# A change to a kernel

A Trainium2 kernel in raw Bass. Each change is traced through the code before it is run; then its result is given, and at the end why.

## The inputs

From the reference program:

~~~python
D_MODEL = 2048
BATCH = 1
SEQ = 256
DEPTH = 1
ATTN_WIDTH = D_MODEL // 2
CONV_WIDTH = D_MODEL - ATTN_WIDTH
D_MIX = ATTN_WIDTH + CONV_WIDTH
DIFF_HEAD_DIM = 64
N_DIFF_HEADS = ATTN_WIDTH // (2 * DIFF_HEAD_DIM)
CONV_KERNEL = 31
Q_BLOCK = 128
PEER_HEADS = 8
PEER_KEYS = 128
N_EXPERTS = PEER_KEYS * PEER_KEYS
PEER_TOPK = 16
PEER_KEY_DIM = 256
PEER_TOK_BLOCK = 64
EPS = 1e-6
IN_COLS = 3 * ATTN_WIDTH + 2 * CONV_WIDTH
kernel_name = "hybrid_diffattn_conformer_peer_block"
_drawn_inputs = setup_inputs
def setup_inputs(seed: int = 0) -> dict:
    key = jax.random.key(seed)
    ks = jax.random.split(key, 24)
    D = D_MODEL
    f32 = jnp.float32
    nrm = lambda k, shape, s: jax.random.normal(k, shape, f32) * s
    gain = lambda k, shape: 1.0 + nrm(k, shape, 0.05)
    return {
        "x": nrm(ks[0], (BATCH, SEQ, D), 1.0),
        "c": nrm(ks[1], (BATCH, D), 1.0),
        "w_ada": nrm(ks[2], (DEPTH, D, 6 * D), 0.2 * D ** -0.5),
        "b_ada": nrm(ks[3], (DEPTH, 6 * D), 0.01),
        "g_pre_mix": gain(ks[4], (DEPTH, D)),
        "g_post_mix": gain(ks[5], (DEPTH, D)),
        "g_pre_ffn": gain(ks[6], (DEPTH, D)),
        "g_post_ffn": gain(ks[7], (DEPTH, D)),
        "w_in": nrm(ks[8], (DEPTH, D, IN_COLS), D ** -0.5),
        "lambda_q1": nrm(ks[9], (DEPTH, DIFF_HEAD_DIM), 0.1),
        "lambda_k1": nrm(ks[10], (DEPTH, DIFF_HEAD_DIM), 0.1),
        "lambda_q2": nrm(ks[11], (DEPTH, DIFF_HEAD_DIM), 0.1),
        "lambda_k2": nrm(ks[12], (DEPTH, DIFF_HEAD_DIM), 0.1),
        "g_subln": gain(ks[13], (DEPTH, 2 * DIFF_HEAD_DIM)),
        "conv_w": nrm(ks[14], (DEPTH, CONV_KERNEL, CONV_WIDTH), CONV_KERNEL ** -0.5),
        "conv_b": nrm(ks[15], (DEPTH, CONV_WIDTH), 0.01),
        "conv_ln_g": gain(ks[16], (DEPTH, CONV_WIDTH)),
        "conv_ln_b": nrm(ks[17], (DEPTH, CONV_WIDTH), 0.01),
        "w_out": nrm(ks[18], (DEPTH, D_MIX, D), D_MIX ** -0.5),
        "peer_wq": nrm(ks[19], (DEPTH, D, PEER_HEADS * PEER_KEY_DIM), D ** -0.5),
        "peer_k1": nrm(ks[20], (DEPTH, PEER_KEYS, PEER_KEY_DIM // 2), (PEER_KEY_DIM // 2) ** -0.5),
        "peer_k2": nrm(ks[21], (DEPTH, PEER_KEYS, PEER_KEY_DIM // 2), (PEER_KEY_DIM // 2) ** -0.5),
        "peer_u": nrm(ks[22], (DEPTH, N_EXPERTS, D), D ** -0.5),
        "peer_v": nrm(ks[23], (DEPTH, N_EXPERTS, D), (PEER_HEADS * PEER_TOPK) ** -0.5),
    }
def setup_inputs(seed=0):
    import zlib
    import numpy as np
    out = dict(_drawn_inputs(seed))
    spreads = {}
    factors = {'g_pre_mix': 3.672,
     'g_post_mix': 4.355,
     'g_post_ffn': 8.0,
     'lambda_q1': 8.0,
     'lambda_k1': 8.0,
     'lambda_k2': 31.777,
     'g_subln': 5.113,
     'conv_b': 8.0,
     'conv_ln_g': 5.733,
     'conv_ln_b': 8.0,
     'lambda_q2': 2.778}
    for name, (base, spread) in spreads.items():
        noise = np.random.default_rng([zlib.crc32(name.encode()), seed]).standard_normal(out[name].shape)
        drawn = base * np.exp(spread * noise) if base else spread * noise
        out[name] = __import__('jax').numpy.asarray(drawn.astype(out[name].dtype))
    for name, factor in factors.items():
        out[name] = (out[name] * factor).astype(out[name].dtype)
    return out
~~~

## The kernel

This version passes the check below. Parts that the changes do not touch are left out, as marked.

~~~python
from contextlib import ExitStack
import math
import concourse.bass as bass
from concourse import mybir
P = 128
D = 2048
T = 256
KC = D // P
HEADS = 8
HEAD_DIM = 64
TAPS = 31
PAD = TAPS - 1
CONV_CHUNKS = 8
PEER_HEADS = 8
KEYS = 128
TOPK = 16
EPS = 1e-6
LAMBDA_INIT = 0.8 - 0.6 * math.exp(-0.3 * 0)
SCALE = 1.0 / math.sqrt(HEAD_DIM)
SLOPES = [2.0 ** (-8.0 * (h + 1.0) / HEADS) for h in range(HEADS)]
FAR = 1e30
LOWEST = -3e38
RAW = 4
WIDE = 8
UNIT = 1024
UCH = UNIT // P
IN_BLOCKS = 40
BLOCKS = D // P
EXPERT_BLOCKS = KEYS
EARLY = 2 * 2 * PEER_HEADS
def at(i, step, first):
    return first if i is None else i * step + first
STEPS = {"w": 1, "p": 2, "a": 1}
class Phase:
    def __init__(self, before, n, pattern, group=None, row=0, ring=RAW):
        assert len(pattern) % ring == 0
        self.ring, self.before = ring, before
        self.landings = before.landings_end if before else [0] * WIDE
        self.landings_end = [k + (n * len(pattern) // ring if place < ring else 0)
                             for place, k in enumerate(self.landings)]
        self.n, self.pattern, self.group, self.row = n, pattern, group, row
        self.u = before.u_end if before else 0
        self.first = {k: before.end[k] if before else 0 for k in "wpa"}
        self.per = len(pattern)
        self.each = {k: pattern.count(k) for k in "wpa"}
        self.u_end = self.u + n * self.per
        self.end = {k: self.first[k] + n * self.each[k] for k in "wpa"}
        self.s, self.s_per, self.s_end = (x["w"] + x["p"] for x in (self.first, self.each, self.end))
        self.block = self.s // 2
    def nth(self, j):
        same = "a" if self.pattern[j] == "a" else "wp"
        return sum(k in same for k in self.pattern[:j])
    def landed(self, j, i):
        return at(i, 16 * (self.per // self.ring), 16 * (self.landings[j % self.ring] + j // self.ring + 1))
    def user_before(self, j):
        if j >= self.ring:
            return self, 0, j - self.ring
        ph = self.before
        while ph and j >= ph.ring:
            ph = ph.before
        return ph and (ph, ph.n - 1, ph.per - ph.ring + j)
    def halves(self, n):
        places = [j for j, k in enumerate(self.pattern) if k != "a"]
        return places[2 * n:2 * n + 2]
    def done(self, j, i):
        kind = self.pattern[j]
        n = STEPS[kind]
        return at(i, n * self.each[kind], n * (self.first[kind] + self.pattern[:j].count(kind) + 1))
PH_SHIFT = Phase(None, KC // 4, "aaaaaaaa", 0, ring=WIDE)
PH_SCALE = Phase(PH_SHIFT, KC // 4, "aaaaaaaa", 1, ring=WIDE)
PH_GLU = Phase(PH_SCALE, BLOCKS // 4, "ppaappaa", 2, ring=WIDE)
PH_CONV = Phase(PH_GLU, BLOCKS // 4, "ppaappaa", 2, PH_GLU.n * 2, WIDE)
PH_QKV = Phase(PH_CONV, (IN_BLOCKS - BLOCKS) // 6, 2 * "ppappapp", 3, ring=WIDE)
PH_ATT = Phase(PH_QKV, (KC - 2 * PH_QKV.n) // 2, "aaaa", 3, PH_QKV.n * 2)
PH_OUT = Phase(PH_ATT, BLOCKS // 2, "wwaawwaa", 4)
PH_WQ = Phase(PH_OUT, BLOCKS // 4, "wwwwwwww")
PH_EARLY = Phase(PH_WQ, EARLY // 2, "pppp")
PH_GATE = Phase(PH_EARLY, KC // 2, "wwawwawwawwa", 5)
PH_UP = Phase(PH_GATE, (EXPERT_BLOCKS - EARLY) // 4 - PH_GATE.n, "wwwwwwww")
PH_DOWN = Phase(PH_UP, EXPERT_BLOCKS // 4, "wwwwwwww")
ATT_UNITS = (0, 3, 6, 8, 10, 12, 14, 16, 16)
PHASES = [PH_SHIFT, PH_SCALE, PH_GLU, PH_CONV, PH_QKV, PH_ATT, PH_OUT, PH_WQ, PH_EARLY, PH_GATE, PH_UP, PH_DOWN]
B_UP = PH_EARLY.block
B_END = B_UP + EXPERT_BLOCKS
# ... lines 85 to 87 left out
ALU = mybir.AluOpType
ACT = mybir.ActivationFunctionType
AXX = mybir.AxisListType.X
def build_block(nc, x, c, w_ada, b_ada, g_vecs, w_in, lambdas, g_subln, conv_w, conv_vecs,
                w_out, peer_wq, peer_keys, peer_u, peer_v, out):
    with ExitStack() as ctx:
        def sb(name, shape, dt=F32):
            return ctx.enter_context(nc.sbuf_tensor(name, shape, dt))
        def sem(name):
            return ctx.enter_context(nc.semaphore(name))
# ... lines 98 to 100 left out
        def region(start, *shape):
            n = int(math.prod(shape))
            v = big[:, start:start + n]
            if len(shape) == 2:
                v = v.rearrange("p (a b) -> p a b", b=shape[1])
            if len(shape) == 3:
                v = v.rearrange("p (a b c) -> p a b c", b=shape[1], c=shape[2])
            return v
# ... lines 109 to 111 left out
        convT = region(8192, CONV_CHUNKS, T)
        conv_sq = region(10240, CONV_CHUNKS, T)
# ... lines 114 to 164 left out
        mod = sb("mod", [P, 6, KC])
        gv = sb("gv", [P, 4, KC])
# ... lines 167 to 171 left out
        def four_rows(v):
            return v.rearrange("p (t k) -> p t k", k=P)
# ... lines 174 to 183 left out
        ps = ctx.enter_context(nc.psum_tensor("ps", [P, 8, 512], F32))
        x_saved = nc.dram_tensor("x_saved", (P, KC * T), F32, kind="Internal").ap()
        landed = [sem(f"landed{j}") for j in range(WIDE)]
        unit_scaled = sem("unit_scaled")
        c_in, x_in, small_in = sem("c_in"), sem("x_in"), sem("small_in")
        hi_ready, lo_ready, split_used, ada_used = (sem("hi_ready"), sem("lo_ready"), sem("split_used"),
                                                    sem("ada_used"))
        lo_pool = sem("lo_pool")
        unit_done = {"w": lo_ready, "p": lo_pool, "a": ada_used}
        gemm_evac = sem("gemm_evac")
        consts, pool = sem("consts"), sem("pool")
        vec, s_first = sem("vec"), sem("s_first")
        sq_ready, ss_ready, var_ready, rs_ready = (sem("sq_ready"), sem("ss_ready"), sem("var_ready"),
                                                   sem("rs_ready"))
        silu_c, mod_sum, mod_ready = sem("silu_c"), sem("mod_sum"), sem("mod_ready")
# ... lines 199 to 204 left out
        conv_stat = sem("conv_stat")
        conv_sq_ready, z_ready, y_ready = sem("conv_sq_ready"), sem("z_ready"), sem("y_ready")
# ... lines 207 to 220 left out
        ada = w_ada.rearrange("(k p) n -> k p n", p=P)
        N_SMALL = 6
        block = ctx.enter_context(nc.Block())
        def low_part(engine, ph, j, i):
            s = ph.s + ph.nth(j)
            engine.wait_ge(hi_ready, at(i, ph.s_per, s + 1))
            steps = STEPS[ph.pattern[j]]
            for n in range(steps):
                part = slice(n * UNIT // steps, (n + 1) * UNIT // steps)
                engine.tensor_tensor(w_lo[:, s % 2, part], ring[j % ph.ring][:, part], w_hi[:, s % 2, part].bitcast(F32),
                                     ALU.subtract).then_inc(unit_done[ph.pattern[j]], 1)
        @block.sync
        def _(sp):
            def slot_free(ph, j, i):
                if i is None:
                    if not ph.user_before(j):
                        return
                    before, it, place = ph.user_before(j)
                    count = before.done(place, it)
                elif j >= ph.ring:
                    before, place, count = ph, j - ph.ring, ph.done(j - ph.ring, i)
                else:
                    before, place = ph, j - ph.ring + ph.per
                    steps = STEPS[ph.pattern[place]] * ph.each[ph.pattern[place]]
                    count = at(i, steps, ph.done(place, None) - steps)
                sp.wait_ge(unit_done[before.pattern[place]], count)
            def bring(ph, i, w, block0=0):
                for j, kind in enumerate(ph.pattern):
                    nth = ph.nth(j)
                    slot_free(ph, j, i)
                    per, src = (ph.each["a"], ada) if kind == "a" else (ph.s_per, w)
                    half = slice((nth % 2) * UNIT, (nth % 2 + 1) * UNIT)
                    if kind == "a":
                        half = slice(ph.group * D + half.start, ph.group * D + half.stop)
                    row = nth // 2 + (ph.row if kind == "a" else block0)
                    if i is None:
                        src = src[row, :, half]
                    else:
                        src = src[bass.ds(i * (per // 2) + row, 1), :, half].rearrange("o p n -> (o p) n")
                    if ph is PH_GATE and i is None and j in (2, 3):
                        sp.wait_ge(oh_used, T // 4)
                    sp.dma_start(ring[j % ph.ring], src).then_inc(landed[j % ph.ring], 16)
            for ph, w, block0 in ((PH_SHIFT, None, 0), (PH_SCALE, None, 0), (PH_GLU, w_in, 0),
                                  (PH_CONV, w_in, PH_CONV.block), (PH_QKV, w_in, BLOCKS), (PH_ATT, None, 0), (PH_OUT, w_out, 0),
# ... lines 265 to 280 left out
        def _(gp):
# ... lines 282 to 300 left out
            gp.affine_select(out=head_row, in_=head_row, compare_op=ALU.not_equal, fill=1.0, base=0,
                             pattern=[[-1, HEADS], [0, P]], channel_multiplier=1).then_inc(consts, 1)
            gp.affine_select(out=head_col, in_=head_col, compare_op=ALU.not_equal, fill=1.0, base=0,
                             pattern=[[1, HEADS], [-1, HEADS]], channel_multiplier=0).then_inc(consts, 1)
            gp.memset(upad[:, :, 0:PAD], 0.0).then_inc(consts, 1)
            def low_parts(ph, start=0):
                with gp.Fori(start, ph.n) as i:
                    for j, kind in enumerate(ph.pattern):
                        if kind == "p":
                            low_part(gp, ph, j, i)
            def last_quarter(dst, norm, done):
                last = slice(KC - 4, KC)
                gp.wait_ge(rs_ready, norm)
                gp.tensor_tensor(mixT[:, last, :], mixT[:, last, :], rs[:, None, :].to_broadcast([P, 4, T]),
                                 ALU.mult).then_inc(pool, 1)
                gp.wait_ge(pool, 6 if norm == 2 else 7)
                gp.tensor_tensor(dst[:, last, :], mixT[:, last, :], xT[:, last, :], ALU.add).then_inc(done, 1)
            def low_of_activations(n_made, n_hi):
                for kc in range(KC):
                    gp.wait_ge(h_made, n_made + kc + 1)
                    gp.wait_ge(h_hi, n_hi + kc + 1)
                    gp.tensor_tensor(a_lo[:, kc, :], h_full[:, kc, :], a_hi[:, kc, :].bitcast(F32), ALU.subtract)\
                        .then_inc(h_ready, 1)
# ... lines 324 to 327 left out
                if PH_GLU.pattern[j] == "p":
                    low_part(gp, PH_GLU, j, None)
            low_parts(PH_GLU, 1)
            low_parts(PH_CONV)
            low_parts(PH_QKV)
            for k in range(PH_ATT.n * PH_ATT.per):
                half = slice((k % 2) * UNIT, (k % 2 + 1) * UNIT)
                gp.wait_ge(unit_scaled, k + 1)
                gp.wait_ge(ada_used, PH_ATT.first["a"] + k - 1)
                gp.tensor_tensor(acc_odd[:, half], acc_odd[:, half], ring[k % PH_ATT.ring], ALU.add)\
                    .then_inc(ada_used, 1)
            gp.wait_ge(gemm_evac, PH_WQ.block)
            last_quarter(xT, 2, x2_pool)
            low_of_activations(KC, KC + 8)
            low_parts(PH_EARLY)
            def gated(i, j):
                gp.wait_ge(oh_ready, at(i, 4, j + 1))
                gp.tensor_tensor(oh2[j][:, 1:4, :], oh2[j][:, 1:4, :],
                                 sel_T[:, 2, bass.ds(at(i, 16, 4 * j + 1), 3)].unsqueeze(2)
                                 .to_broadcast([P, 3, P]), ALU.mult).then_inc(gated_pool, 1)
            def meet_early(i, j):
                gp.wait_ge(w_evac, at(i, 4, j + 1))
                dst = routed_by_token[:, bass.ds(at(i, 16, 4 * j), 4), 0:EARLY]
                gp.tensor_tensor(dst, dst, early_w[:, j % 2], ALU.mult).then_inc(w_early, 1)
            gp.wait_ge(selT_copied, 1)
            for j in range(4):
# ... lines 354 to 366 left out
        def _(act):
            act.dma_start(cT[:, :], c).then_inc(c_in, 16)
            act.dma_start(mod_b[:, :], b_ada).then_inc(small_in, 16)
            act.dma_start(gv[:, :, :], g_vecs).then_inc(small_in, 16)
            act.dma_start(gsub[:, :], g_subln).then_inc(small_in, 16)
            act.dma_start(conv_wt, conv_w).then_inc(small_in, 16)
# ... lines 373 to 377 left out
            act.wait_ge(x_in, 16)
            act.activation(squares, xT, ACT.Square).then_inc(sq_ready, 1)
            act.wait_ge(lam_dots, 2)
            act.activation(lam_exp, lam_sum, ACT.Exp).then_inc(lam_e, 1)
            def root(n):
                act.wait_ge(var_ready, n)
                act.activation(rs, rs, ACT.Sqrt).then_inc(rs_ready, 1)
            def modulated(shift, n):
                for kc in range(KC):
                    act.wait_ge(t_ready, n + kc + 1)
                    act.activation(a_hi[:, kc, :], hT[:, kc, :], ACT.Identity, bias=mod[:, shift, kc:kc + 1])\
                        .then_inc(h_hi, 1)
            def hi(ph, j, i):
                s = ph.s + ph.nth(j)
                act.wait_ge(landed[j % ph.ring], ph.landed(j, i))
                if s >= 2 or i is not None:
                    act.wait_ge(split_used, at(i, ph.s_per, s - 1))
                act.activation(w_hi[:, s % 2, :], ring[j % ph.ring], ACT.Copy).then_inc(hi_ready, 1)
            def chunk(buf, b0, i, per):
                if i is None:
                    return buf[:, b0, :]
                return buf[:, bass.ds(i * per + b0, 1), :].rearrange("p o t -> p (o t)")
            def whole(b0, i, per):
                act.wait_ge(split_used, at(i, 2 * per, 2 * b0 + 2))
            def evac(buf, first_block):
                def put(b0, i, per):
                    whole(b0, i, per)
                    act.activation(chunk(buf, b0 - first_block, i, per), ps[:, b0 % 2, 0:T], ACT.Copy)\
                        .then_inc(gemm_evac, 1)
                return put
            def split_and_put(ph, i, put, first=False, skip=0):
                for j, kind in enumerate(ph.pattern[skip:], skip):
                    if kind != "a":
                        hi(ph, j, i)
                        if ph.nth(j) % 2 and not (first and ph.nth(j) == 1):
                            put(ph.block + ph.nth(j) // 2 - 1, i, ph.s_per // 2)
            def run(ph, put, start=0, first=False):
                if first:
                    split_and_put(ph, None, put, True)
                    start = 1
                with act.Fori(start, ph.n) as i:
                    split_and_put(ph, i, put)
            to_proj = evac(proj, 0)
            def to_glu(b0, i, per):
                if b0 % 2 == 0:
                    to_proj(b0, i, per)
                    return
                whole(b0, i, per)
                act.activation(chunk(proj, b0, i, per), ps[:, b0 % 2, 0:T], ACT.Sigmoid).then_inc(gemm_evac, 1)
# ... lines 427 to 439 left out
            def exps(h):
                act.wait_ge(neg_max, h + 1)
                for m in range(2):
                    for qb, (a, b) in enumerate(((0, 128), (128, 384))):
                        done = act.activation(probs[:, h % 2, m, a:b], probs[:, h % 2, m, a:b], ACT.Exp,
                                              bias=mx[h % 2][:, 2 * m + qb:2 * m + qb + 1], scale=SCALE,
                                              accum_out=sums[h % 2][:, 2 * m + qb:2 * m + qb + 1])
                done.then_inc(exp_done, 1)
            exps(0)
            exps(1)
            for h in range(HEADS):
# ... lines 451 to 458 left out
                for k in range(ATT_UNITS[h], ATT_UNITS[h + 1]):
                    j, i = k % PH_ATT.per, k // PH_ATT.per
                    kc = PH_ATT.row + k // 2
                    act.wait_ge(landed[j % PH_ATT.ring], PH_ATT.landed(j, i))
                    act.activation(ring[j % PH_ATT.ring], ring[j % PH_ATT.ring], ACT.Copy, scale=cT[:, kc:kc + 1])\
                        .then_inc(unit_scaled, 1)
                act.wait_ge(o_copied, h + 1)
                act.activation(o_sq[:, h, :], oT[:, h, :], ACT.Square).then_inc(o_sq_ready, 1)
                if h == 2:
                    act.wait_ge(conv_stat, 1)
                    act.activation(conv_sq, convT, ACT.Square).then_inc(conv_sq_ready, 1)
                if h == 5:
                    act.wait_ge(conv_var, 1)
                    act.activation(stat[:, 1, :], stat[:, 1, :], ACT.Sqrt).then_inc(conv_rs, 1)
                if h == 6:
                    act.wait_ge(conv_n, 1)
                    for ch in range(CONV_CHUNKS):
                        act.activation(convT[:, ch, :], convT[:, ch, :], ACT.Silu, bias=conv_v[:, 2, ch:ch + 1],
                                       scale=conv_v[:, 1, ch:ch + 1]).then_inc(z_ready, 1)
            for n in range(4):
                act.wait_ge(z_ready, 2 * n + 2)
                act.activation(a_hi[:, 2 * n:2 * n + 2, :], convT[:, 2 * n:2 * n + 2, :], ACT.Copy).then_inc(h_hi, 1)
            act.wait_ge(o_var, 1)
            act.activation(o_rs[0:HEADS, :], o_rs[0:HEADS, :], ACT.Sqrt).then_inc(o_root, 1)
            for j in range(2):
                hi(PH_OUT, j, None)
# ... lines 485 to 490 left out
            def mix_out(b0, i, per):
                whole(b0, i, per)
                b = b0 - PH_OUT.block
                gate = mod[:, 2, bass.ds(at(i, per, b), 1)]
                act.activation(chunk(mixT, b, i, per), ps[:, b0 % 2, 0:T], ACT.Copy, scale=gate)\
                    .then_inc(gemm_evac, 1)
                act.activation(chunk(squares, b, i, per), ps[:, b0 % 2, 0:T], ACT.Square).then_inc(sq_ready, 1)
            act.wait_ge(mod_ready, 2)
            act.wait_ge(h_ready, KC + 8)
            for j in range(2, PH_OUT.per):
# ... lines 501 to 528 left out
            def gelu_stays(b0, i, per):
                whole(b0, i, per)
                act.activation(chunk(routed_v, b0 - B_UP, i, per), ps[:, b0 % 2, 0:T], ACT.Gelu)\
                    .then_inc(gemm_evac, 1)
# ... lines 533 to 540 left out
            def gated(i, j):
                act.wait_ge(oh_ready, at(i, 4, j + 1))
                act.activation(oh2[j][:, 0, :], oh2[j][:, 0, :], ACT.Copy,
                               scale=sel_T[:, 2, bass.ds(at(i, 16, 4 * j), 1)]).then_inc(gated_act, 1)
            def put_weights(i, j):
                act.wait_ge(oh_used, at(i, 4, j + 1))
                bank = ps[:, 2 + j % 4, :].rearrange("p (a b) -> p a b", a=4)
                act.activation(routed_by_token[:, bass.ds(at(i, 16, 4 * j), 4), EARLY:], bank[:, :, EARLY:], ACT.Copy)
                if i is not None or j >= 2:
                    act.wait_ge(w_early, at(i, 4, j - 1))
                act.activation(early_w[:, j % 2], bank[:, :, 0:EARLY], ACT.Copy).then_inc(w_evac, 1)
# ... lines 552 to 562 left out
            def gelu(b0, i, per):
                whole(b0, i, per)
                rel = b0 - PH_GATE.block
                if rel >= 2 or i is not None:
                    act.wait_ge(routed, at(i, per, rel - 1))
                act.activation(gel[:, b0 % 2, :], ps[:, b0 % 2, 0:T], ACT.Gelu).then_inc(gemm_evac, 1)
# ... lines 569 to 573 left out
            def down(i):
                for j in range(PH_DOWN.per):
                    if j % 2 == 0:
                        if i is not None:
                            act.wait_ge(split_used, at(i, PH_DOWN.per, PH_DOWN.s + j + 2 - PH_DOWN.per))
                        act.activation(a_hi[:, j // 2, :], chunk(routed_v, j // 2, i, PH_DOWN.per // 2), ACT.Copy)\
                            .then_inc(at_hi, 1)
                    hi(PH_DOWN, j, i)
# ... lines 582 to 592 left out
        def _(pe):
            def sum_squares(counts, bank=7, order=(0, 1, 2, 3)):
                for n in range(KC):
                    kc = 4 * order[n // 4] + n % 4
                    pe.wait_ge(sq_ready, counts[kc])
                    done = pe.matmul(ps[:, bank, 0:T], ones[:, :], squares[:, kc, :], start=n == 0, stop=n == KC - 1)
                done.then_inc(ss_ready, 1)
            def modulation(group, units):
                acc = (acc_even, acc_odd, acc_even, acc_odd, acc_even, acc_last)[group]
                for dc in range(KC):
                    if dc % UCH == 0:
                        pe.wait_ge(ada_used, units - 1 + dc // UCH)
                    done = pe.matmul(ps[:, 6, group * KC + dc:group * KC + dc + 1], acc[:, dc * P:(dc + 1) * P],
                                     ones[:, 0:1], start=True, stop=True)
                done.then_inc(mod_sum, 1)
            def product(ph, n, i, chunks=None):
                b = ph.block + n
                if b >= 2 or i is not None:
                    pe.wait_ge(gemm_evac, at(i, ph.s_per // 2, b - 1))
                for half in range(2):
                    place = ph.halves(n)[half]
                    steps = STEPS[ph.pattern[place]]
                    for k in range(UCH):
                        kc = half * UCH + k
                        if k * steps % UCH == 0:
                            pe.wait_ge(unit_done[ph.pattern[place]],
                                       ph.done(place, i) - (steps - 1 - k * steps // UCH))
                        if chunks is not None:
# ... lines 621 to 625 left out
            def run(ph, chunks=None, after=None):
                if chunks:
                    for n in range(ph.s_per // 2):
                        product(ph, n, None, chunks if n == 0 else None)
                        if after:
                            after(n, None)
                with pe.Fori(1 if chunks else 0, ph.n) as i:
                    for n in range(ph.s_per // 2):
                        product(ph, n, i)
                        if after:
                            after(n, i)
# ... lines 637 to 644 left out
            def scores(h):
                if h >= 2:
                    pe.wait_ge(s_read, h - 1)
                q, k = proj[:, 16 + h, :], proj[:, 24 + h, :]
                for m in range(2):
                    r = slice(64 * m, 64 * m + 64)
                    bank = 2 + 2 * (h % 2) + m
                    pe.matmul(ps[:, bank, 0:128], q[r, 0:128], k[r, 0:128], start=True, stop=True)
                    done = pe.matmul(ps[:, bank, 128:384], q[r, 128:256], k[r, :], start=True, stop=True)
                done.then_inc(s_ready, 1)
            scores(0)
            scores(1)
            modulation(2, PH_CONV.end["a"])
            for n in range(4):
                if n >= 2:
                    pe.wait_ge(vt_copied, n - 1)
                for j in range(4):
                    done = pe.transpose(ps[:, 7 * (n % 2), j * P:(j + 1) * P],
                                        proj[:, 32 + 2 * n + j // 2, (j % 2) * P:(j % 2 + 1) * P], ident[:, :])
                done.then_inc(vt_ready, 1)
            def over_channels(src, ready):
                pe.wait_ge(*ready)
                for ch in range(CONV_CHUNKS):
                    done = pe.matmul(ps[:, 7, 0:T], ones[:, :], src[:, ch, :], start=ch == 0,
                                     stop=ch == CONV_CHUNKS - 1)
                done.then_inc(ss_ready, 1)
            def head_squares(h):
                pe.wait_ge(o_sq_ready, h + 1)
                return pe.matmul(ps[0:HEADS, 7, 0:T], head_col[:, h, :], o_sq[:, h, :], start=h == 0,
                                 stop=h == HEADS - 1)
            for h in range(HEADS):
                if h + 2 < HEADS:
                    scores(h + 2)
                if h == HEADS - 1:
                    pe.wait_ge(mod_ready, 2)
                    modulation(3, PH_ATT.end["a"])
                pe.wait_ge(a_ready, h + 1)
                pe.wait_ge(vt_copied, 4)
                if h >= 1:
                    pe.wait_ge(aT_copied, h)
                for j in range(3):
                    done = pe.transpose(ps[:, 0, j * P:(j + 1) * P], probs[:, h % 2, 0, j * P:(j + 1) * P],
# ... lines 687 to 703 left out
                if h >= 5:
                    head_squares(h - 1)
            head_squares(HEADS - 1).then_inc(o_ss, 1)
            pe.wait_ge(o_root, 1)
            for h in range(HEADS):
# ... lines 709 to 712 left out
            def mix_sum(b, i):
                pe.wait_ge(sq_ready, at(i, 2, b + 2))
                src = squares[:, b, :] if i is None else \
                    squares[:, bass.ds(i * 2 + b, 1), :].rearrange("p o t -> p (o t)")
                return pe.matmul(ps[:, 7, 0:T], ones[:, :], src, start=i is None and b == 0, stop=False,
                                 skip_group_check=True)
            def behind(n, i):
                if n or i is not None:
                    mix_sum(n - 1, i)
            y_chunks = [KC + kc // 2 + 1 for kc in range(KC)]
            run(PH_OUT, chunks=y_chunks, after=behind)
            modulation(4, PH_OUT.end["a"])
            mix_sum(BLOCKS - 1, None).then_inc(ss_ready, 1)
            sum_squares([KC + 2 + (0, 1, 3, 2)[kc // 4] for kc in range(KC)], order=(0, 1, 3, 2))
            run(PH_WQ, chunks=[KC + 9 + kc for kc in range(KC)])
            pe.wait_ge(gemm_evac, B_UP)
# ... lines 729 to 748 left out
            def weights(i, j):
                pe.wait_ge(gated_act, at(i, 4, j + 1))
                pe.wait_ge(gated_pool, at(i, 4, j + 1))
                if i is not None:
                    pe.wait_ge(w_evac, at(i, 4, j - 3))
                for t in range(4):
                    done = pe.matmul(ps[:, 2 + j, t * P:(t + 1) * P], oh2[j][:, t, :], oh1[j][:, t, :],
                                     start=True, stop=True)
                done.then_inc(oh_used, 1)
# ... lines 758 to 766 left out
            def down(i):
                for j in range(PH_DOWN.per):
                    blk = j // 2
                    if j % 2 == 0:
                        pe.wait_ge(at_lo, at(i, PH_DOWN.per // 2, blk + 1))
                    pe.wait_ge(lo_ready, PH_DOWN.done(j, i))
                    for k in range(UCH):
                        dt = (j % 2) * UCH + k
# ... lines 775 to 780 left out
            pe.wait_ge(gemm_evac, B_END)
            pe.wait_ge(mod_ready, 4)
            down(None)
            with pe.Fori(1, PH_DOWN.n) as i:
# ... lines 785 to 787 left out
        def _(dve):
            count = [0]
            def link(ins):
                count[0] += 1
                ins.then_inc(vec, 1)
                dve.wait_ge(vec, count[0])
            def bcast_t(v, n=KC):
                return v[:, None, :].to_broadcast([P, n, T])
            def inverse_variance(bank, n, dst, done):
                link(dve.tensor_scalar(dst, bank, 1.0 / n, EPS, ALU.mult, ALU.add))
                dve.reciprocal(dst, dst).then_inc(done, 1)
            dve.wait_ge(silu_c, 1)
            def ada_step(ph, j, i, acc):
                nth, unit = ph.nth(j), ring[j % ph.ring]
                dve.wait_ge(landed[j % ph.ring], ph.landed(j, i))
                dst = acc[:, (nth % 2) * UNIT:(nth % 2 + 1) * UNIT]
                if i is None and ph.row == 0 and nth < 2:
                    dve.tensor_scalar(dst, unit, cT[:, 0:1], None, ALU.mult).then_inc(ada_used, 1)
                    return
                dve.wait_ge(ada_used, at(i, ph.each["a"], ph.first["a"] + nth - 1))
                kc = at(i, ph.each["a"] // 2, ph.row + nth // 2)
                dve.scalar_tensor_tensor(dst, unit, cT[:, bass.ds(kc, 1)], dst, ALU.mult, ALU.add)\
                    .then_inc(ada_used, 1)
            def sums_of(ph, acc):
                for j in range(ph.per):
                    ada_step(ph, j, None, acc)
                with dve.Fori(1, ph.n) as i:
                    for j in range(ph.per):
                        ada_step(ph, j, i, acc)
            def lo(ph, j, i):
                low_part(dve, ph, j, i)
            def residual(dst, done):
                for q in range(3):
                    s = slice(4 * q, 4 * q + 4)
                    link(dve.tensor_tensor(mixT[:, s, :], mixT[:, s, :], bcast_t(rs, 4), ALU.mult))
                    dve.tensor_tensor(dst[:, s, :], mixT[:, s, :], xT[:, s, :], ALU.add).then_inc(done, 1)
            def mod_add(a, b, *ready):
                if ready:
                    dve.wait_ge(*ready)
                link(dve.tensor_tensor(mod[:, a:b, :], ps[:, 6, a * KC:b * KC].rearrange("p (a b) -> p a b", b=KC),
                                       mod_b[:, a * KC:b * KC].rearrange("p (a b) -> p a b", b=KC), ALU.add))
            def scaled(group, g):
                dve.scalar_tensor_tensor(mod[:, group, :], mod[:, group, :], 1.0, gv[:, g, :], ALU.add, ALU.mult)\
                    .then_inc(mod_ready, 1)
            def modulated(scale, shift, n):
                for kc in range(KC + 1):
                    if kc < KC:
                        dve.scalar_tensor_tensor(hT[:, kc, :], xT[:, kc, :], mod[:, scale, kc:kc + 1], rs, ALU.mult,
                                                 ALU.mult).then_inc(t_ready, 1)
                    if kc >= 1:
                        dve.wait_ge(t_ready, n + kc)
                        dve.tensor_scalar(h_full[:, kc - 1, :], hT[:, kc - 1, :], mod[:, shift, kc - 1:kc], None,
                                          ALU.add).then_inc(h_made, 1)
# ... lines 841 to 853 left out
            scaled(1, 0)
            dve.wait_ge(mod_ready, 1)
            dve.wait_ge(rs_ready, 1)
            modulated(1, 0, 0)
            def mixed(ph, i, acc, skip=0):
                for j, kind in enumerate(ph.pattern[skip:], skip):
                    if kind == "w":
                        lo(ph, j, i)
                    if kind == "a":
                        ada_step(ph, j, i, acc)
            def glu(first, i):
                dve.wait_ge(gemm_evac, at(i, 2, 2 * first + 2))
                pair = [proj[:, bass.ds(at(i, 2, 2 * first + k), 1), :].rearrange("p o t -> p (o t)")
                        for k in range(2)]
                dst = upad[:, bass.ds(at(i, 1, first), 1), PAD:PAD + T].rearrange("p o t -> p (o t)")
                dve.tensor_tensor(dst, pair[0], pair[1], ALU.mult).then_inc(glu_ready, 1)
            def conv_tap(ch, j, ntap):
                if isinstance(j, int) and j == 0:
                    dve.tensor_scalar(chan(convT, ch), chan(upad, ch)[:, 0:T], wcol(ch, 0), bcol(ch), ALU.mult,
                                      ALU.add).then_inc(tap, 1)
                    return
                dve.wait_ge(tap, ntap)
                dve.scalar_tensor_tensor(chan(convT, ch), chan(upad, ch)[:, bass.ds(j, T)], wcol(ch, j),
                                         chan(convT, ch), ALU.mult, ALU.add).then_inc(tap, 1)
            def chan(buf, ch):
                if isinstance(ch, int):
                    return buf[:, ch, :]
                return buf[:, bass.ds(ch, 1), :].rearrange("p o t -> p (o t)")
            def wcol(ch, j):
                if isinstance(ch, int):
                    return conv_wt[:, ch, bass.ds(j, 1)]
                return conv_wt[:, bass.ds(ch, 1), j:j + 1].rearrange("p o t -> p (o t)")
            def bcol(ch):
                return conv_v[:, 0, ch:ch + 1] if isinstance(ch, int) else conv_v[:, 0, bass.ds(ch, 1)]
# ... lines 888 to 900 left out
            def qkv(i):
                if i is None:
                    steps = [(1, k, TAPS + k) for k in range(TAPS)]
                else:
                    steps = [(i * 2 + n, k, i * (2 * TAPS) + (2 * k + n - 1)) for k in range(TAPS) for n in range(2)]
                for j, kind in enumerate(PH_QKV.pattern):
                    if kind == "w":
                        lo(PH_QKV, j, i)
                    if kind == "a":
                        ada_step(PH_QKV, j, i, acc_odd)
                    for step in steps[j * len(steps) // PH_QKV.per:(j + 1) * len(steps) // PH_QKV.per]:
                        conv_tap(*step)
# ... lines 913 to 917 left out
            def head_scores(h):
                dve.wait_ge(s_ready, h + 1)
                if h >= 2:
                    dve.wait_ge(aT_ready, h - 1)
                for m in range(2):
                    done = dve.scalar_tensor_tensor(probs[:, h % 2, m, :], distm, -SLOPES[h] / SCALE,
                                                    ps[:, 2 + 2 * (h % 2) + m, 0:384], ALU.mult, ALU.add)
                    done.then_inc(s_read_m[m], 1)
                for m in range(2):
                    dve.wait_ge(s_read_m[m], h + 1)
                    for qb, (a, b) in enumerate(((0, 128), (128, 384))):
                        done = dve.tensor_reduce(mx[h % 2][:, 2 * m + qb:2 * m + qb + 1], probs[:, h % 2, m, a:b],
                                                 AXX, ALU.max)
                link(done)
                dve.tensor_scalar(mx[h % 2], mx[h % 2], -SCALE, None, ALU.mult).then_inc(neg_max, 1)
            s_read_m = (s_first, s_read)
            def head_combine(h):
                p, r = probs[:, h % 2], rcp[h % 2]
                dve.wait_ge(exp_done, h + 1)
                link(dve.reciprocal(r, sums[h % 2]))
                link(dve.tensor_scalar(r[:, 2:4], r[:, 2:4], neg_lam, None, ALU.mult))
                for qb, (a, b) in enumerate(((0, 128), (128, 384))):
                    done = dve.tensor_scalar(p[:, 1, a:b], p[:, 1, a:b], r[:, 2 + qb:3 + qb], None, ALU.mult)
                link(done)
                for qb, (a, b) in enumerate(((0, 128), (128, 384))):
                    done = dve.scalar_tensor_tensor(p[:, 0, a:b], p[:, 0, a:b], r[:, qb:qb + 1], p[:, 1, a:b],
                                                    ALU.mult, ALU.add)
                done.then_inc(a_ready, 1)
            head_scores(0)
            head_scores(1)
            mod_add(2, 3, mod_sum, 3)
            dve.tensor_tensor(mod[:, 2, :], mod[:, 2, :], gv[:, 1, :], ALU.mult).then_inc(mod_ready, 1)
            for n in range(4):
                dve.wait_ge(vt_ready, n + 1)
                dve.tensor_copy(v_tok[:, 4 * n:4 * n + 4, :],
                                ps[:, 7 * (n % 2), :].rearrange("p (a b) -> p a b", a=4)).then_inc(vt_copied, 1)
            for h in range(HEADS):
                head_combine(h)
                if h == 6:
                    dve.wait_ge(conv_rs, 1)
                    dve.tensor_tensor(convT, convT, bcast_t(stat[:, 1, :], 8), ALU.mult).then_inc(conv_n, 1)
                if h + 2 < HEADS:
                    head_scores(h + 2)
                if h == 1:
                    dve.wait_ge(ss_ready, 2)
                    link(dve.tensor_scalar(stat[:, 0, :], ps[:, 7, 0:T], 1.0 / (P * CONV_CHUNKS), None, ALU.mult))
                    dve.tensor_tensor(convT, convT, bcast_t(stat[:, 0, :], 8), ALU.subtract).then_inc(conv_stat, 1)
                if h == 4:
                    dve.wait_ge(ss_ready, 3)
                    inverse_variance(ps[:, 7, 0:T], P * CONV_CHUNKS, stat[:, 1, :], conv_var)
            dve.wait_ge(o_ss, 1)
            inverse_variance(ps[0:HEADS, 7, 0:T], P, o_rs[0:HEADS, :], o_var)
            def low_of(n, src):
                dve.wait_ge(h_hi, KC + n + 1)
                dve.tensor_tensor(a_lo[:, 2 * n:2 * n + 2, :], src, a_hi[:, 2 * n:2 * n + 2, :].bitcast(F32),
                                  ALU.subtract).then_inc(h_ready, 1)
# ... lines 974 to 999 left out
            dve.wait_ge(rs_ready, 3)
            dve.wait_ge(mod_ready, 3)
            dve.wait_ge(x2_ready, 3)
            dve.wait_ge(x2_pool, 1)
# ... lines 1004 to 1012 left out
                def chain(ins, before_max=False):
                    step[0] += 1
                    ins.then_inc(vec, 1)
                    dve.wait_ge(vec, r * CHAIN_STEPS + (base + step[0]))
                    if before_max:
                        dve.memset(tiny[:, 7:8], 0.0)
# ... lines 1019 to 1061 left out
            count[0] = base + 2 * PEER_HEADS * CHAIN_STEPS
            dve.wait_ge(vec, count[0])
            dve.memset(tiny[:, 6:7], 0.0).then_inc(gate_in, 1)
            dve.wait_ge(gate_exp, 1)
# ... lines 1066 to 1073 left out
            def one_hots(i, j):
                if i is not None:
                    dve.wait_ge(oh_used, at(i, 4, j - 3))
                for which, rows in enumerate((oh1, oh2)):
                    d = dve.tensor_tensor(rows[j], iota[:, None, :].to_broadcast([P, 4, P]),
                                          sel_T[:, which, bass.ds(at(i, 16, 4 * j), 4)].unsqueeze(2)
                                          .to_broadcast([P, 4, P]), ALU.is_equal)
                d.then_inc(oh_ready, 1)
# ... lines 1082 to 1087 left out
            def route(b0, i, per):
                dve.wait_ge(gemm_evac, at(i, per, b0 + 1))
                b = b0 - B_UP
                dst = routed_v[:, b, :] if i is None else \
                    routed_v[:, bass.ds(i * per + b, 1), :].rearrange("p o t -> p (o t)")
                dve.tensor_tensor(dst, dst, gel[:, b0 % 2, :], ALU.mult).then_inc(routed, 1)
            def up_body(ph, i, first=False, skip=0):
                for j, kind in enumerate(ph.pattern[skip:], skip):
                    if kind == "a":
                        ada_step(ph, j, i, acc_last)
                    if kind == "w":
                        lo(ph, j, i)
                        if ph.nth(j) % 2 and not (first and ph.nth(j) == 1):
                            route(ph.block + ph.nth(j) // 2 - 1, i, ph.s_per // 2)
# ... lines 1102 to 1112 left out
            def down(i):
                for j in range(PH_DOWN.per):
                    if j % 2 == 0:
                        src = routed_v[:, j // 2, :] if i is None else \
                            routed_v[:, bass.ds(i * (PH_DOWN.per // 2) + j // 2, 1), :].rearrange("p o t -> p (o t)")
                        dve.wait_ge(at_hi, at(i, PH_DOWN.per // 2, j // 2 + 1))
                        dve.tensor_tensor(a_lo[:, j // 2, :], src, a_hi[:, j // 2, :].bitcast(F32), ALU.subtract)\
                            .then_inc(at_lo, 1)
                    lo(PH_DOWN, j, i)
# ... lines 1122 to 1135 left out
CHAIN_STEPS = 14
def kernel(x, c, w_ada, b_ada, g_pre_mix, g_post_mix, g_pre_ffn, g_post_ffn, w_in, lambda_q1, lambda_k1,
# ... lines 1138 to 1142 left out
    def columns(v):
        return np.asarray(v).reshape(-1, P).T
    def blocks(w):
        w = np.asarray(w)
        return np.ascontiguousarray(w.reshape(KC, P, -1, P).transpose(2, 1, 0, 3)).reshape(-1, P, D)
# ... lines 1148 to 1170 left out
    aps = {n: nc.dram_tensor("in_" + n, a.shape, mybir.dt.from_np(a.dtype), kind="ExternalInput").ap()
           for n, a in arrays.items()}
    out = nc.dram_tensor("out_0", (P, KC * T), F32, kind="ExternalOutput").ap()
# ... lines 1174 to 1178 left out
~~~

## The check

Each version is built for the chip and then run in the instruction-level simulator with its race detector on. The run must end, and the outputs must be finite and agree with the reference within bounds. A version can fail by a data race, a semaphore race, a deadlock, NaN or inf, wrong values, a read of memory that it has not written, or a refusal by the build. The simulator fills memory that was never written with NaN and refuses most reads of bytes that still belong to an earlier tile. The race detector takes semaphore waits and drains, with what follows from them, as order. Queue order serves between TensorE's matmuls and transposes, except in the row-tile case below; on another engine it does not order a compute instruction's write after an earlier compute instruction's read, whatever the distance. It also counts as data races, when nothing orders them, two engines on one PSUM bank and 32-partition quadrant, reads included; two matmuls from different row tiles of one tiling mode into one bank and quadrant; and two Pool instructions in which different Q7 cores both read or both write the same 16 partitions, the cores being counted from each operand's start partition. A wait on an engine's compute instruction covers its earlier compute instructions. Most reads of SBUF or PSUM bytes last written under another tensor's name are refused, padding included.

## Change 1, to the kernel above

~~~diff
--- before.py
+++ after.py
@@ -331,6 +331,9 @@
             low_parts(PH_CONV)
             low_parts(PH_QKV)
             for k in range(PH_ATT.n * PH_ATT.per):
+                if k == ATT_UNITS[3]:
+                    gp.wait_ge(conv_stat, 1)
+                    gp.tensor_tensor(conv_sq, convT, convT, ALU.mult).then_inc(conv_sq_ready, 1)
                 half = slice((k % 2) * UNIT, (k % 2 + 1) * UNIT)
                 gp.wait_ge(unit_scaled, k + 1)
                 gp.wait_ge(ada_used, PH_ATT.first["a"] + k - 1)
@@ -464,9 +467,6 @@
                         .then_inc(unit_scaled, 1)
                 act.wait_ge(o_copied, h + 1)
                 act.activation(o_sq[:, h, :], oT[:, h, :], ACT.Square).then_inc(o_sq_ready, 1)
-                if h == 2:
-                    act.wait_ge(conv_stat, 1)
-                    act.activation(conv_sq, convT, ACT.Square).then_inc(conv_sq_ready, 1)
                 if h == 5:
                     act.wait_ge(conv_var, 1)
                     act.activation(stat[:, 1, :], stat[:, 1, :], ACT.Sqrt).then_inc(conv_rs, 1)
@@ -654,7 +654,6 @@
                 done.then_inc(s_ready, 1)
             scores(0)
             scores(1)
-            modulation(2, PH_CONV.end["a"])
             for n in range(4):
                 if n >= 2:
                     pe.wait_ge(vt_copied, n - 1)
@@ -675,9 +674,8 @@
             for h in range(HEADS):
                 if h + 2 < HEADS:
                     scores(h + 2)
-                if h == HEADS - 1:
-                    pe.wait_ge(mod_ready, 2)
-                    modulation(3, PH_ATT.end["a"])
+                if h == 2:
+                    modulation(2, PH_CONV.end["a"])
                 pe.wait_ge(a_ready, h + 1)
                 pe.wait_ge(vt_copied, 4)
                 if h >= 1:
@@ -719,6 +717,8 @@
             def behind(n, i):
                 if n or i is not None:
                     mix_sum(n - 1, i)
+                if n == 1 and i is None:
+                    modulation(3, PH_ATT.end["a"])
             y_chunks = [KC + kc // 2 + 1 for kc in range(KC)]
             run(PH_OUT, chunks=y_chunks, after=behind)
             modulation(4, PH_OUT.end["a"])
@@ -945,8 +945,6 @@
                 done.then_inc(a_ready, 1)
             head_scores(0)
             head_scores(1)
-            mod_add(2, 3, mod_sum, 3)
-            dve.tensor_tensor(mod[:, 2, :], mod[:, 2, :], gv[:, 1, :], ALU.mult).then_inc(mod_ready, 1)
             for n in range(4):
                 dve.wait_ge(vt_ready, n + 1)
                 dve.tensor_copy(v_tok[:, 4 * n:4 * n + 4, :],
@@ -958,6 +956,9 @@
                     dve.tensor_tensor(convT, convT, bcast_t(stat[:, 1, :], 8), ALU.mult).then_inc(conv_n, 1)
                 if h + 2 < HEADS:
                     head_scores(h + 2)
+                if h == 3:
+                    mod_add(2, 3, mod_sum, 3)
+                    dve.tensor_tensor(mod[:, 2, :], mod[:, 2, :], gv[:, 1, :], ALU.mult).then_inc(mod_ready, 1)
                 if h == 1:
                     dve.wait_ge(ss_ready, 2)
                     link(dve.tensor_scalar(stat[:, 0, :], ps[:, 7, 0:T], 1.0 / (P * CONV_CHUNKS), None, ALU.mult))
~~~

### Trace

1. The hunks, in order.
 - Pool, ATT loop: at `k == ATT_UNITS[3]` (8), wait `conv_stat` 1, then `conv_sq = convT*convT`, incrementing `conv_sq_ready`.
 - ACT: the `h == 2` Square with its `conv_stat` wait goes.
 - PE: `modulation(2, ...)` leaves the place before the v transposes and goes to `h == 2` (bank 6, columns 32..47, acc_even, `mod_sum`).
 - PE: at `h == HEADS - 1`, `wait_ge(mod_ready, 2)` and `modulation(3, PH_ATT.end["a"])` go. The latter returns in `behind` at n == 1, i None (bank 6, columns 48..63, acc_odd).
 - DVE: `mod_add(2, 3, mod_sum, 3)` and the gate multiply move to `h == 3`.

2. Counts of `ada_used`. PH_SHIFT and PH_SCALE have 4*8 = 32 units each, giving 64. PH_GLU adds 16 (80), PH_CONV 16 (96). PH_QKV has n = 4 with 4 "a" per trip, giving 112. PH_ATT has n = (16-8)/2 = 4 with 4 per trip, so first = 112 and end = 128. PH_OUT.first["a"] = 128, with "a" at j = 2, 3, 6, 7.

3. Pool square: does it deadlock? Before k = 8 Pool needs `unit_scaled` 8. ACT makes units 0..7 in h = 0..2, none of which waits for the square any more. `conv_stat` comes from DVE at h == 1 after `ss_ready` 2. DVE's consumer, `ss_ready` 3, is at h == 4. The PE call of `over_channels` on conv_sq is in lines left out, but the increment needs nothing later than what ACT needed in its old place. No printed cycle.

4. Pool square: is it legal and ordered? Both operands are fp32 SBUF, with no PSUM. convT is last written by DVE's subtract, whose increment is `conv_stat`. The old contents of conv_sq's bytes: Pool has passed `unit_scaled` 8, so ACT is past h = 1. `conv_stat` brings in DVE and the PE matmuls behind `ss_ready` 2. Afterwards convT is rewritten by DVE at h == 6, in order after DVE's own wait on `ss_ready` 3, hence after PE's `conv_sq_ready` wait. Closed by those waits.

5. modulation(2) at h == 2. acc_even was complete at 96, and the waits are for 95 and 96. Its next writer is DVE's PH_OUT step, after `mod_add(2, 3, mod_sum, 3)` has waited for 3. Groups 0 and 1 give `mod_sum` 1 and 2, so 3 is this one. The acc_even read is protected.

6. Can PE at h == 2 and DVE at h == 3 block each other? PE needs `scores(4)`, i.e. `s_read` 3, from `head_scores(2)` in DVE's h = 0. DVE at h == 3 needs only PE's h == 2 entry. `mod_ready` 2 is then made well before ACT's `act.wait_ge(mod_ready, 2)` ahead of `mix_out`. No cycle.

7. Bank 6: with `wait_ge(mod_ready, 2)` removed, can modulation(3) write while DVE reads columns 32..47? The read is at DVE h == 3. PE waits `a_ready` 5 at h == 4, a later DVE increment, and DVE itself waited for the `link`. By PH_OUT the read is over. Apart from bank 6 itself, the printed bank uses in attention are 0, 2..5 and 7; others may stand in lines left out, such as 687 to 703.

8. modulation(3) inside PH_OUT. `behind(1, None)` runs after product 1 is issued. `mix_sum(0)` holds an open group in bank 7, while modulation writes bank 6, so no has_written bits are cleared across banks. acc_odd has no printed writer in PH_OUT. Data placement is sound.

9. The removed modulation(3) also contained waits: `pe.wait_ge(ada_used, units - 1 + dc // UCH)`, i.e. 127 and 128, in PE's h == 7. What else rested on them? PE passed 128 before `head_squares(HEADS - 1).then_inc(o_ss, 1)`, and DVE does `dve.wait_ge(o_ss, 1)` before PH_OUT. So Pool's k = 15 increment (to 128) was ordered before DVE's first PH_OUT increment. That path is gone.

10. Is there another path from Pool k = 15 to DVE's PH_OUT j = 2? The step waits `landed[2]`. SP's `slot_free` for PH_OUT j = 2 has user_before = (PH_ATT, 3, place 2), whose done is 3*4 + 112 + 3 = 127, Pool's k = 14. DVE's own wait is `at(None, ..., 128 + 0 - 1)` = 127, again k = 14. Slots 0 and 1 need k = 12 and 13. ACT only makes `unit_scaled` 16 at h == 6, which precedes Pool's add and does not follow it. After the loop Pool's next act is `gp.wait_ge(gemm_evac, PH_WQ.block)`, with no signal to anyone. The gp square's `conv_sq_ready` is at k = 8, too early to cover k = 15.

11. Could the DVE step come behind a unit that SP issues after j = 3? DVE's first "a" in PH_OUT is j = 2, and the next "w" units are j = 4, 5. `mixed` handles j in pattern order, so j = 2 precedes them. DVE's PH_OUT call is in lines 974 to 999, left out; the printed `ada_step` supplies only the waits of step 10.

12. Consequence. With `ada_used` at 127, Pool's k = 15 and DVE's j = 2 may both increment, unordered. Either one brings it to 128. Waiting for 128 are SP's `slot_free` for PH_OUT j = 3, DVE's j = 3 step, and now PE's modulation(3). If DVE's increment comes first, SP may overwrite `ring[3]` while Pool k = 15 still reads it, and PE may read acc_odd before the last half is added. The wait can be met by different increments, which is a semaphore race. In likely timing Pool's add is long finished, so values would come out right, but order by elapsed time is not order to the detector.

13. Weighing. The square, the bank 6 traffic and the gate readiness close. The fault that stands is the loss of PE's wait for 128 before `o_ss`. It is present in the order graph whatever the timing, and the data conflicts on `ring[3]` and acc_odd only follow from the ambiguous count. The forecast is a semaphore race on `ada_used`; the remaining doubt is a hidden wait in the left-out DVE lines.

Verdict before the run: it fails with a semaphore race (chance of passing: 17 in 100).

### Result

The version failed with a semaphore race.

~~~text
SemaphoreRace: DVE (I-8193) increments semaphore 115:ada_used from 128 to 129 and is not ordered after SP (I-701)'s wait for it >= 128, which can be met by Pool (I-1559) (incremented it to 128) and also by this update: on hardware the wait may pass after either.
~~~

## Trying a fix

Steps 9 and 12 found it: Pool (I-1559), the k = 15 add, makes 128; DVE (I-8193) makes 129, and its PH_OUT j = 2 step could equally have met SP (I-701)'s wait. One correction to step 10: with `ph.row == 0` and nth 0 that step has no `ada_used` wait. DVE needs 128 first.

~~~diff
--- before.py
+++ after.py
@@ -968,4 +968,5 @@
                     inverse_variance(ps[:, 7, 0:T], P * CONV_CHUNKS, stat[:, 1, :], conv_var)
             dve.wait_ge(o_ss, 1)
+            dve.wait_ge(ada_used, PH_ATT.end["a"])
             inverse_variance(ps[0:HEADS, 7, 0:T], P, o_rs[0:HEADS, :], o_var)
             def low_of(n, src):
~~~

All 128 earlier increments come from DVE itself and Pool, so the new DVE wait is met only by Pool's last add, and each PH_OUT increment follows what SP's and PE's waits for 128 counted. Besides `conv_stat` and the earlier `ada_used` counts, made by then, Pool needs `unit_scaled` 16, made at h == 6, so no cycle is visible. The moves stay as changed. The remaining risk is a left-out reuse of the bytes of acc_odd or conv_sq, which the first error may have hidden. Chance of passing: 82 in 100.

The patched version passed the check.

The run confirms that DVE's wait for 128 closes the reported race and that no other fault stopped the check; the patched version was not run on a chip. It cures the fault and keeps the moves. Unlike in the failing version, `inverse_variance` waits for Pool's last add too, as it did through `o_ss` before the change. A wait on PE before `o_ss` could serve as well. That nth 0 skips the wait rests on a left-out call passing `i` as None.

## Why change 1 failed

The rule behind the check's message is that an increment that a wait did not count must be ordered after that wait or after the increments it counted. Before the change, PE's wait inside `modulation(3, PH_ATT.end["a"])` gave that order through `o_ss`. On a chip, if Pool lags, the failing code lets SP's DMA overwrite `ring[3]` under Pool's read, and PE read `acc_odd` early. Whether timing reaches that was not run.

The trace in hindsight. The forecast was right, and step 9 decided it with the loss of PE's wait for 128 before `o_ss`. Recounted: 64, 80, 96, 112, 128; place 2 gives 12 + 115 = 127 and place 3 gives 12 + 116 = 128.

Steps 10 and 12 err on DVE's waits. PH_OUT has `row` 0, so on a call with `i` None, likely in the left-out lines, `ada_step` returns before its `ada_used` wait for nth 0 and 1. Place 2 is held to 127 only through `landed[2]` and SP, and place 3 to 128 only through `landed[3]` and SP. The gap is the same.

Step 6 errs in one detail: DVE at `h == 3` does not need only PE's `h == 2` entry. Its moved `mod_add` stands after `head_scores(5)`, which waits for `s_ready` 6 from `scores(5)` at PE's `h == 3`, and for `aT_ready` 4. The `s_ready` wait closes no cycle: `scores(5)` itself needs `s_read` 4 from DVE's `h == 1`, and the printed waits of PE's `h == 2` ahead of it need nothing later than `a_ready` 3 from DVE's `h == 2`. The lines that raise `aT_ready` are left out, but the patched version ran to its end.

Step 4's order after PE's `conv_sq_ready` wait and step 11's DVE call rest on left-out lines, and step 12's likely timing is a guess. The first result settles the doubt of step 13: no hidden DVE wait closed the gap. In the patched version both dangers of step 12 are gone, since DVE's first PH_OUT increment follows Pool's k = 15.

To carry over. When a block with semaphore waits is moved later on one engine, list what later signals of that engine carried from those waits, and check every counter that two engines increment in turn: an increment that a wait does not count must still come after that wait or after the increments it counts. Here it was enough that DVE's first PH_OUT increment came after Pool's last.
